# A change to a kernel

A Trainium2 kernel in Tile. Each change is traced through the code before it is run; then its result is given, and at the end why.

## The inputs

From the reference program:

~~~python
D_MODEL = 1024
BATCH = 1
SEQ = 256
DEPTH = 2
ATTN_HEADS = 8
ATTN_HEAD_DIM = 64
ATTN_WIDTH = ATTN_HEADS * ATTN_HEAD_DIM
MOBA_BLOCK = 256
MOBA_TOPK = 3
Q_CHUNK = 16
SGU_GROUPS = 8
SGU_WIDTH = 512
SGU_GROUP_DIM = SGU_WIDTH // SGU_GROUPS
SGU_CHUNK = 128
SSM_WIDTH = 512
SSM_GROUP_DIM = 16
SSM_GROUPS = SSM_WIDTH // SSM_GROUP_DIM
SSM_STATE = 64
N_BRANCHES = 3
OFF_K = ATTN_WIDTH
OFF_V = 2 * ATTN_WIDTH
OFF_SGU = 3 * ATTN_WIDTH
OFF_SSM = OFF_SGU + 2 * SGU_WIDTH
OFF_GATE = OFF_SSM + SSM_WIDTH
IN_COLS = OFF_GATE + N_BRANCHES * D_MODEL
D_FF_DENSE = 2816
N_EXPERTS = 8
TOP_K = 2
D_FF_EXPERT = 3584
N_DENSE = (DEPTH + 1) // 2
N_MOE = DEPTH // 2
DN_ALPHA = (2.0 * DEPTH) ** 0.25
DN_BETA = (8.0 * DEPTH) ** -0.25
LN_EPS = 1e-5
kernel_name = 'hybrid_moba_sgu_s5_moe_deepnorm'
~~~

The reference program's inputs, by name, type and shape:

~~~text
x: float32 [1, 256, 1024]
w_in: float32 [2, 1024, 6144]
gate_bias: float32 [2, 3, 1024]
sgu_ws: float32 [2, 8, 128, 128]
sgu_bias: float32 [2, 8, 128]
sgu_ln_g: float32 [2, 8, 64]
sgu_ln_b: float32 [2, 8, 64]
ssm_lam_re: float32 [2, 32, 64]
ssm_lam_im: float32 [2, 32, 64]
ssm_log_dt: float32 [2, 32]
ssm_b_re: float32 [2, 32, 64, 16]
ssm_b_im: float32 [2, 32, 64, 16]
ssm_c_re: float32 [2, 32, 16, 64]
ssm_c_im: float32 [2, 32, 16, 64]
ssm_d: float32 [2, 512]
ssm_w_glu: float32 [2, 512, 512]
ssm_b_glu: float32 [2, 512]
p_attn: float32 [2, 512, 1024]
p_sgu: float32 [2, 512, 1024]
p_ssm: float32 [2, 512, 1024]
w_out: float32 [2, 1024, 1024]
ln1_g: float32 [2, 1024]
ln1_b: float32 [2, 1024]
ffn_w_gate: float32 [1, 1024, 2816]
ffn_w_up: float32 [1, 1024, 2816]
ffn_w_down: float32 [1, 2816, 1024]
moe_router: float32 [1, 1024, 8]
moe_router_bias: float32 [1, 8]
moe_w_gate: float32 [1, 8, 1024, 3584]
moe_w_up: float32 [1, 8, 1024, 3584]
moe_w_down: float32 [1, 8, 3584, 1024]
ln2_g: float32 [2, 1024]
ln2_b: float32 [2, 1024]
~~~

## The kernel

This version passes the check below. Parts that the changes do not touch are left out, as marked.

~~~python
import contextlib
import itertools
import math
import numpy as np
import concourse.bass as bass
import concourse.tile as tile
from concourse import mybir
F32 = mybir.dt.float32
F32R = mybir.dt.float32r
I32 = mybir.dt.int32
BF16 = mybir.dt.bfloat16
AF = mybir.ActivationFunctionType
OP = mybir.AluOpType
AX = mybir.AxisListType
PSUM = bass.MemoryType.PSUM
# ... lines 16 to 18 left out
NE = 8
ALPHA = (2.0 * L) ** 0.25
EPS = 1e-5
MAGIC = 12582912.0
# ... lines 23 to 32 stand in the diff
C_N = 192
def host_layouts(i):
    f = {k: np.asarray(v) for k, v in i.items()}
    ca = np.ascontiguousarray
# ... lines 37 to 59 left out
    c = np.zeros((128, C_N), np.float32)
# ... lines 61 to 69 left out
    o["cst"] = c
# ... lines 71 to 92 left out
class Unit:
    def __init__(self, src, mm, after=None, us=2.57, cost=0.0, of=None):
        self.src, self.mm, self.after, self.us, self.cost, self.of = src, mm, after, us, cost, of
        self.load = None
        self.pre, self.before, self.flush, self.bar, self.look, self.hl = (), [], False, False, LOOK, None
        self.raw = None
class Side:
    def __init__(self):
        self.lanes, self.hold, self.turn, self.done = {}, {}, 0, set()
    def add(self, lane, name, gen):
        self.lanes.setdefault(lane, []).append((name, gen))
        self.hold.setdefault(lane, 0.0)
    def _step(self, lane):
        q = self.lanes[lane]
# ... lines 107 to 113 left out
        if c < 0:
            self.hold[lane] = -c
# ... lines 116 to 128 left out
    def finish(self, name):
        lane = next((k for k, q in self.lanes.items() if any(n == name for n, _ in q)), None)
        n = 0
        while lane is not None and name not in self.done:
            if self.lanes.get("P"):
                self._step("P")
            self._step(lane)
            n += 1
            assert n < 10000, name
class K:
    def __init__(self, nc, tc, a, ctx):
        self.nc, self.tc, self.a = nc, tc, a
        e = ctx.enter_context
        self.cp = e(tc.tile_pool(name="cp", bufs=1))
        self.wp = e(tc.tile_pool(name="wp", bufs=WB))
        self.side = Side()
# ... lines 145 to 151 stand in the diff
    def big(self, name):
        return self.wx.tile([128, 2048], F32, tag="wx", name=name)
    def mm(self, name):
        return self.mp.tile([128, 512], F32, tag="mm", name=name)
    def ax(self, name):
        return self.axp.tile([128, 512], F32, tag="ax", name=name)
    def hl(self, h, l, src, scale=None):
        if scale is None:
            self.nc.scalar.activation(h, src, AF.Copy)
            self.nc.vector.tensor_tensor(l, src, h.bitcast(F32), op=OP.subtract)
# ... lines 162 to 168 stand in the diff
                at = src() if callable(src) and not box else src
                if not box and fine:
                    w = self.wp.tile([128, 2048], F32, tag="wf", name=nm)
                    box.extend(w[:, 1024 * i:1024 * i + 1024] for i in range(2))
                if fine:
                    self.nc.sync.dma_start(box[j], src[:, 1024 * j:1024 * j + 1024])
                elif not box:
                    kind = "w" if self.cycle is None else self.next_kind()
                    if kind == "g":
                        if len(self.ring) < 2 * PG:
                            self.ring.extend(self.g4(nm) for _ in range(2))
                        else:
# ... lines 181 to 201 stand in the diff
        self.nxt += 1
        if u.raw:
            u.hl = tuple(src() for src in u.raw)
        elif u.of is None and u.hl is None:
# ... lines 206 to 208 left out
    def stream(self, units, rate):
        late, credit = None, 0.0
        self.units, self.nxt = units, 0
        for i, u in enumerate(units):
            credit = min(credit + u.us * rate(i), 3.0)
            if u.flush:
                if late is not None:
                    late()
                    late = None
                for f in u.before:
# ... lines 219 to 223 left out
            if late is not None and u.pre:
                late()
                late = None
            for name in u.pre:
                self.side.finish(name)
            for f in () if u.flush else u.before:
                f()
            u.mm(*(u.of or u).hl)
            if late is not None:
# ... lines 233 to 235 left out
            credit -= self.side.advance(credit, u.us)
        if late is not None:
            late()
    def prod_st(self, o, wh, wl, nk, ncol, c0, xh, xl, t=slice(0, 256)):
        mm = self.nc.tensor.matmul
        for k in range(nk):
            s = slice(k * ncol + c0, k * ncol + c0 + 128)
            x = slice(k * 256 + t.start, k * 256 + t.stop)
            mm(o, wh[:, s], xh[:, x], start=k == 0, stop=False)
            mm(o, wh[:, s], xl[:, x], start=False, stop=False)
            mm(o, wl[:, s], xh[:, x], start=False, stop=k == nk - 1)
    def prod_mv(self, o, xh, xl, xs, wh, wl, ws, first, last):
        mm = self.nc.tensor.matmul
        n = len(xs)
        for k in range(n):
            mm(o, xh[:, xs[k]], wh[:, ws[k]], start=first and k == 0, stop=False)
            mm(o, xh[:, xs[k]], wl[:, ws[k]], start=False, stop=False)
            mm(o, xl[:, xs[k]], wh[:, ws[k]], start=False, stop=last and k == n - 1)
    def st_units(self, src, nm, after):
        out = []
        for h in range(2):
            qs = self.halves(src[h], nm)
            box = []
            for j in range(2):
                def mm(wh, wl, j=j, box=box):
                    if j == 0:
                        box.append(self.mm(nm))
                    self.prod_st(box[0][:, 256 * j:256 * j + 256], wh, wl, 8, 128, 0, self.XTH, self.XTL)
# ... lines 264 to 267 left out
    def mv_units(self, blocks, xh, xl, by_quarter=False):
        first, second = [], []
        for src, nm, after in blocks:
            qs = [q for h in range(2) for q in self.halves(src[h], nm, by_quarter and not (first or h))]
            ps = {}
            for c, out in ((0, first), (1, second)):
                for q in range(4):
                    def mm(wh, wl, c=c, q=q, nm=nm, ps=ps):
                        if q == 0:
                            ps[c] = self.mm(nm)
                        xs = []
                        for k in (2 * q, 2 * q + 1):
                            x_h, c0 = xh(k)
                            x_l, _ = xl(k)
                            xs.append(slice(c0 + 128 * c, c0 + 128 * c + 128))
                        ws = [slice(0, 512), slice(512, 1024)]
                        self.prod_mv(ps[c], x_h, x_l, xs, wh, wl, ws, q == 0, q == 3)
# ... lines 285 to 287 left out
                    out.append(Unit(qs[q], mm, aft if q == 3 else None, us=1.29, of=of))
        if by_quarter:
            return [u for pair in zip(first, second) for u in pair]
        return first + second
    def consts(self):
        nc, cp, a = self.nc, self.cp, self.a
        G = nc.gpsimd
        cst = cp.tile([128, C_N], F32, name="cst")
        G.dma_start(cst, a["cst"])
        self.cst = cst
        ones = cp.tile([128, 128], F32, name="ones")
        G.memset(ones, 1.0)
        self.ones = ones
        ident = cp.tile([128, 128], F32, name="ident")
        G.affine_select(out=ident, in_=ones, pattern=[[-1, 128]], compare_op=OP.is_equal,
                        fill=0.0, base=0, channel_multiplier=1)
        self.ident = ident
        mask = cp.tile([128, 384], F32, name="mask")
        G.memset(mask, 0.0)
        for o in (0, 256):
            G.affine_select(out=mask[:, o:o + 128], in_=mask[:, o:o + 128], pattern=[[-1, 128]],
                            compare_op=OP.is_ge, fill=-1e30, base=0, channel_multiplier=1)
        self.mask = mask
        self.mhalf = cp.tile([128, 1], F32, name="mhalf")
        G.memset(self.mhalf, -0.5)
        s0, s1 = self.big("S0"), self.big("S1")
        self.SB = s0[:, 0:1024]
        self.SC = [s0[:, 1024:2048], s1[:, 0:1024]]
        self.ST = [s1[:, 1024:1536], s1[:, 1536:2048]]
        for t in (s0, s1):
            G.memset(t, 0.0)
        self.hb = cp.tile([128, 56], F32, name="hb")
        G.tensor_scalar(self.hb, cst[:, C_GB:C_GB + 56], 0.5, None, op0=OP.mult)
    def s5_tiny(self):
        nc, cp = self.nc, self.cp
        V = nc.vector
        n = [0, 0]
        tn = self.g4("tn")
        def t(k=None):
            n[0] += 1
            if k is not None and not isinstance(k, str):
                return k
            if k:
                return cp.tile([128, 32], F32, name=k)
            j = 32 * (n[0] % 24)
            return tn[:, j:j + 32]
        rden, dt, r, rm1, cs, sn, cm1 = (tn[:, 32 * j:32 * j + 32] for j in range(24, 31))
        def tt(x, y, op, out=None):
            out = t(out)
            V.tensor_tensor(out, x, y, op=op)
# ... lines 338 to 349 left out
        A, M, S = OP.add, OP.mult, OP.subtract
        def exp_(x, e=None, em1=None):
            y = ts(x, -87.0, 88.0, OP.max, OP.min)
            k = ts(y, 1.0 / math.log(2.0), MAGIC, M, A)
            k = ts(k, -MAGIC, 0.0, A, A)
            f = stt(k, -0.693359375, y, M, A)
            f = stt(k, 0.00021219444170128554, f, M, A)
            p = ts(f, EXP_C[5], 0.0, M, A)
            yield cost()
            for c in (EXP_C[4], EXP_C[3], EXP_C[2], EXP_C[1]):
                p = stt(p, c, f, A, M)
            f2 = tt(f, f, M)
            q = stt(p, EXP_C[0], f2, A, M)
            q = tt(q, f, A)
            yield cost()
            s = t()
            V.tensor_scalar(s.bitcast(I32), k, 127.0, 8388608.0, op0=A, op1=M)
            qs = tt(q, s, M)
            tt(qs, s, A, out=e)
            if em1 is not None:
                stt(s, -1.0, qs, A, A, out=em1)
        lre = self.cst[:, C_LRE:C_LRE + 32]
        lim = self.cst[:, C_LIM:C_LIM + 32]
# ... lines 373 to 375 left out
        nc.vector.tensor_tensor(den, den, rden, op=A)
        nc.vector.reciprocal(rden, den)
        yield from exp_(self.cst[:, C_LDT:C_LDT + 32], dt)
# ... lines 379 to 382 left out
        k = ts(th, 1.0 / (2 * math.pi), MAGIC, M, A)
        k = ts(k, -MAGIC, 0.0, A, A)
        ph = stt(k, -6.28125, th, M, A)
        ph = stt(k, -0.0019350051879882812, ph, M, A)
        ph = stt(k, -3.019916050561733e-07, ph, M, A)
        yield cost()
        x = ts(ph, 0.5, 0.0, M, A)
        x2 = tt(x, x, M)
        p = ts(x2, SIN_C[4], 0.0, M, A)
        for c in SIN_C[3::-1]:
            p = stt(p, c, x2, A, M)
        yield cost()
        s = stt(p, 1.0, x, A, M)
        p = ts(x2, COS_C[5], 0.0, M, A)
        for c in COS_C[4::-1]:
            p = stt(p, c, x2, A, M)
        yield cost()
        stt(s, -2.0, s, M, M, out=cm1)
        ts(cm1, 1.0, 0.0, A, A, out=cs)
        ts(stt(p, 1.0, s, A, M), 2.0, 0.0, M, A, out=sn)
        self.LT = [cp.tile([128, 4, 32], F32, name=f"LT{i}") for i in range(2)]
        self.GT = [cp.tile([128, 4, 32], F32, name=f"GT{i}") for i in range(2)]
        def cmul(x_, y_, o=(None, None)):
            re = tt(tt(x_[0], y_[0], M), tt(x_[1], y_[1], M), S, out=o[0])
            im = tt(tt(x_[0], y_[1], M), tt(x_[1], y_[0], M), A, out=o[1])
            return re, im
        def unit(z, o=(None, None)):
            f = tt(tt(z[0], z[0], M), tt(z[1], z[1], M), A)
            f = ts(f, -0.5, 1.5, M, A)
            return tt(z[0], f, M, out=o[0]), tt(z[1], f, M, out=o[1])
        lt = lambda k: (self.LT[0][:, k], self.LT[1][:, k])
        gt = lambda m: (self.GT[0][:, m], self.GT[1][:, m])
        l1 = tt(r, cs, M, out=lt(0)[0]), tt(r, sn, M, out=lt(0)[1])
        ar = tt(tt(r, cm1, M), rm1, A)
        nlim = ts(lim, -1.0, 0.0, M, A)
# ... lines 418 to 440 left out
    def s5(self, l):
# ... lines 442 to 458 left out
        for g in range(2):
# ... lines 460 to 467 left out
            nc.scalar.activation(yc5[:, :, :, 2 * g:2 * g + 2], p4.rearrange("p l b c -> p b c l"), AF.Copy)
# ... lines 469 to 471 left out
        self.hl(h0, l0, yc)
        self.gin = (h0, l0)
        yield 1.0
    def s5_tables(self, l):
        G = self.nc.gpsimd
# ... lines 477 to 498 left out
    def s5_u(self, U):
        nc = self.nc
        u4 = self.uS.rearrange("p (b m c) -> p b m c", b=4, m=4)
        for g in range(2):
# ... lines 503 to 508 left out
            nc.scalar.activation(U[:, 512 * g:512 * g + 512], pu, AF.Copy)
            yield 0.1
    def s5_prep(self, l, spill):
        par = self.s5par.pop(l)
        for b in range(4):
# ... lines 514 to 516 left out
            if spill:
                for o, t in zip(self.s5_parts(b), (bt, self.SC[b % 2], self.ST[b % 2])):
# ... lines 519 to 524 left out
    def s5_reload(self, l):
        for b in range(4):
# ... lines 527 to 529 left out
            for o, t in zip(self.s5_parts(b), (bt, self.SC[b % 2], self.ST[b % 2])):
# ... lines 531 to 536 left out
    def s5_block(self, l, b, bc):
# ... lines 538 to 566 left out
        cp4 = self.sp.tile([128, 3, 4, 32], F32, tag="cpad", name="cpad", bufs=1)
# ... lines 568 to 572 left out
        d = self.cst[:, C_D + 16 * l + 4 * b:C_D + 16 * l + 4 * b + 4, None]
        nc.gpsimd.tensor_tensor(cp4[:, 2], self.ident[:, None, 96:128].to_broadcast([128, 4, 32]),
                                d.to_broadcast([128, 4, 32]), op=OP.mult)
        yield from cm(self.SB, self.GT, bre, bim, False)
        yield -2.5
        bt = self.g4("bt")
        for i in range(2):
            pt = self.ax("pt")
            for j in range(4):
                s = slice(512 * i + 128 * j, 512 * i + 128 * j + 128)
                nc.tensor.transpose(pt[:, 128 * j:128 * j + 128], self.SB[:, s], self.ident)
            nc.scalar.activation(bt[:, 512 * i:512 * i + 512], pt, AF.Copy)
            yield 0.1
        yield from cm(SC, self.LT, cre, cim, True)
# ... lines 587 to 595 left out
        nc.scalar.activation(t4[:, :, 3], kk3, AF.Copy)
        for lo in range(3):
            for m in range(lo + 1):
                s = 3 - lo + m
                nc.scalar.activation(t4[32 * m:32 * m + 32, :, lo], kk3[32 * s:32 * s + 32], AF.Copy)
        yield 0.1
        return bt
    def s5_scan(self, l, b, ct, st):
# ... lines 604 to 618 left out
        nc.scalar.activation(vt[:, 512:1024], pp, AF.Copy)
# ... lines 620 to 644 left out
        py = self.ax("py")
# ... lines 646 to 652 left out
        nc.scalar.activation(U4[:, :, b], py[:, 0:256].rearrange("p (a c) -> p a c", a=4), AF.Copy)
        yield 0.1
        self.scanned[l] = b + 1
    def sgu(self, l):
        nc = self.nc
        V, G = nc.vector, nc.gpsimd
# ... lines 659 to 661 left out
        G.affine_select(out=w3, in_=w3, pattern=[[0, 8], [1, 128]], compare_op=OP.is_ge, fill=0.0,
                        base=0, channel_multiplier=-1)
# ... lines 664 to 710 left out
    def sgu_loads(self, l):
        G = self.nc.gpsimd
# ... lines 713 to 718 left out
    def attention(self, l):
# ... lines 720 to 725 left out
        for hp in range(4):
# ... lines 727 to 759 left out
            for e in range(2):
                pt = self.ax("ptr")
# ... lines 762 to 778 left out
    def ln_params(self, l, n, last=False):
        if last:
            t = self.big("lnp")
            g, b = t[:, 0:1024], t[:, 1024:2048]
        else:
            g, b = self.g4("lng"), self.g4("lnb")
        for t, i in ((g, 2 * n), (b, 2 * n + 1)):
            self.nc.gpsimd.dma_start(t, self.a["ln"][l, i:i + 1, :].to_broadcast([128, 1024]))
        self.gb = (g, b)
    def stats(self, st, z, h):
        self.nc.vector.bn_stats(st[:, h], z[:, 512 * h:512 * h + 512])
    def ln(self, z, out, st):
        nc = self.nc
        V, G = nc.vector, nc.gpsimd
# ... lines 793 to 801 left out
    def x_transpose(self, c):
# ... lines 803 to 805 left out
        for g in range(2):
            pt = self.ax("xtp")
# ... lines 808 to 829 left out
    def mixer(self, l):
        nc, a = self.nc, self.a
        V = nc.vector
        side = self.side
        units = []
        xt = lambda t: (lambda k: (t, 256 * k))
        def to(name, fn, done=None):
# ... lines 837 to 905 left out
        for j2 in range(2):
# ... lines 907 to 912 left out
            def after(j2=j2, box=box):
# ... lines 914 to 917 left out
                for t in range(2):
                    c = 48 + 4 * l + 2 * j2 + t
                    nc.scalar.activation(self.sg[:, 512 * j2 + 256 * t:512 * j2 + 256 * t + 256],
                                         box[0][:, 256 * t:256 * t + 256], AF.Tanh, bias=self.hb[:, c:c + 1],
                                         scale=0.5)
                V.scalar_tensor_tensor(self.sg[:, s], self.sg[:, s], 1.0, self.yc[:, s], op0=OP.add, op1=OP.mult)
                self.hl(self.yg[0][:, s], self.yg[1][:, s], self.sg[:, s], scale=0.5)
# ... lines 925 to 930 left out
        def merged(h):
            mh.append(self.g4(f"mh{h}", F32R))
            ml.append(self.g4(f"ml{h}", F32R))
            self.hl(mh[h], ml[h], self.mg[h], scale=0.5)
        def wo_pre():
            self.ln_params(l, 0)
# ... lines 937 to 952 left out
        wo[2].before.append(wo_pre)
        wo[13].before.append(lambda: self.x_transpose(0))
        if l == 1:
            self.r0 = self.route(0)
            for i in (14, 15):
                wo[i].before.append(lambda: next(self.r0))
        units += wo
        units[20].before.append(lambda: self.sgu_loads(l))
        return units
    def ffn(self, l):
# ... lines 963 to 965 left out
        units = []
# ... lines 967 to 974 left out
        def turn(c):
# ... lines 976 to 978 left out
            pt = self.ax("fpt")
            for j in range(4):
                nc.tensor.transpose(pt[:, 128 * j:128 * j + 128], sgs[c][:, 128 * j:128 * j + 128], self.ident)
            h, lo = (z[0].rearrange("p (k t) -> p k t", k=4)[:, :, 128 * c:128 * c + 128] for z in (hth, htl))
            self.hl(h, lo, pt.rearrange("p (k t) -> p k t", k=4))
# ... lines 984 to 986 left out
        units[7].before.append(lambda: self.x_transpose(1))
        units[11].before.append(lambda: turn(0))
        def gu(i):
            out = []
            qs = self.halves(a["ffn_gu"][i - 4], "fw")
            box = []
            for n in range(2):
                def mm(wh, wl, n=n):
                    if n == 0:
                        box.append(self.mm("f"))
                    self.prod_st(box[0][:, 256 * n:256 * n + 256], wh, wl, 8, 128, 0, self.XTH, self.XTL)
                def after():
# ... lines 999 to 1005 left out
                    self.hl(hth[i // 4][:, s], htl[i // 4][:, s], sg)
# ... lines 1007 to 1010 left out
        units[18].before.append(lambda: turn(1))
        ps = {}
        self.z = [None, None]
        def d_mm(wh, wl, k, c):
            if k == 0 and c == 0:
                self.ln_params(l, 1)
# ... lines 1017 to 1020 left out
            for h in range(2):
                x = slice(256 * (k % 4) + 128 * c, 256 * (k % 4) + 128 * c + 128)
                self.prod_mv(ps[c, h], hth[k // 4], htl[k // 4], [x], wh, wl, [slice(512 * h, 512 * h + 512)],
# ... lines 1024 to 1029 left out
        for i in range(11):
            qs = self.halves(a["ffn_d"][i], "fd")
            for j in range(2):
                k = 2 * i + j
                if k < 16:
                    def mm(wh, wl, k=k):
                        for c in range(2):
                            d_mm(wh, wl, k, c)
                    units.append(Unit(qs[j], mm))
                else:
                    u = Unit(qs[j], lambda wh, wl, k=k: d_mm(wh, wl, k, 0),
                             (lambda: d_after(0)) if k == 21 else None, us=1.29)
                    units.append(u)
                    tail.append(Unit(None, lambda wh, wl, k=k: d_mm(wh, wl, k, 1),
                                     (lambda: d_after(1)) if k == 21 else None, us=1.29, of=u))
        tail[4].before.append(lambda: self.x_transpose(0))
        units += tail
        for i, u in enumerate(units[-18:]):
            u.look = LOOK + min(FL, 1 + i // 2)
        return units
    def route(self, c):
        nc = self.nc
        V, cp = nc.vector, self.cp
        if c == 0:
            T3 = lambda n: cp.tile([128, 2, 8], F32, name=n)
            self.lg, self.rank, self.sel, self.pos, self.rtmp = (T3(n) for n in ("lg", "rank", "sel", "pos", "rtmp"))
            self.selb = cp.tile([128, 2, 8], BF16, name="selb")
# ... lines 1057 to 1060 left out
        for k in range(8):
            x = slice(256 * k + 128 * c, 256 * k + 128 * c + 128)
            w = slice(16 * k, 16 * k + 16)
            mm(ps[0:16, 0:128], self.rhl[:, w], self.XTH[:, x], start=k == 0, stop=False)
            mm(ps[0:16, 0:128], self.rhl[:, w], self.XTL[:, x], start=False, stop=k == 7)
# ... lines 1066 to 1083 left out
        mm(pp[:, 0:8], self.before, self.selb[:, c], start=True, stop=c == 0)
# ... lines 1085 to 1088 left out
    def counts(self):
        nc = self.nc
        V, G = nc.vector, nc.gpsimd
        at = itertools.count(768, 8)
        self.small = lambda: self.rc[:, (o := next(at)):o + 8]
        self.rankof, self.number, self.first, self.cnt = (self.small() for _ in range(4))
        G.iota(self.number, pattern=[[1, 8]], base=0, channel_multiplier=0, allow_small_or_imprecise_dtypes=True)
        r3 = self.rankof.rearrange("p (a b) -> p a b", b=2)
        for j, base in ((0, 0), (1, 4)):
            G.iota(r3[:, :, j], pattern=[[1, 4]], base=base, channel_multiplier=0,
# ... lines 1099 to 1105 left out
    def sort_experts(self):
        V, cp = self.nc.vector, self.cp
        key, rank, idx = (self.small() for _ in range(3))
        gt, eq = (z.rearrange("p c e f -> p (c e f)")[:, 0:64].rearrange("p (e f) -> p e f", e=8) for z in self.cmp)
        self.turn = self.rc[:, 960:1024].rearrange("p (s e) -> p s e", e=8)
        self.posp, self.wep = (self.rc[:, o:o + 16].rearrange("p (c s) -> p c s", c=2) for o in (928, 944))
        self.idx = cp.tile([128, 8], I32, name="idxi")
        V.tensor_tensor(key, self.cnt, self.first, op=OP.add)
        me = key[:, :, None].to_broadcast([128, 8, 8])
        ot = key[:, None, :].to_broadcast([128, 8, 8])
        V.tensor_tensor(eq, ot, me, op=OP.is_equal)
        V.tensor_tensor(gt, ot, me, op=OP.is_gt)
        V.tensor_tensor(eq, eq, self.lt8, op=OP.mult)
        V.tensor_tensor(gt, gt, eq, op=OP.add)
        yield 1.0
        V.tensor_reduce(rank, gt, axis=AX.X, op=OP.add)
        self.by_count = rank
        V.tensor_tensor(self.turn, rank[:, None, :].to_broadcast([128, 8, 8]),
                        self.rankof[:, :, None].to_broadcast([128, 8, 8]), op=OP.is_equal)
        V.tensor_tensor(gt, self.turn, self.number[:, None, :].to_broadcast([128, 8, 8]), op=OP.mult)
        V.tensor_reduce(idx, gt, axis=AX.X, op=OP.add)
        V.tensor_copy(self.idx, idx)
        yield 1.0
        yield from self.by_turn(self.posp, self.pos)
# ... lines 1130 to 1136 left out
    def route_weights(self):
        yield -20.0
        nc = self.nc
        V, cp = nc.vector, self.cp
        T3 = lambda n: cp.tile([128, 2, 8], F32, name=n)
        t1, t2, self.we = T3("top1"), T3("top2"), T3("we")
        lg, tmp, sel = self.lg, self.rtmp, self.sel
        vv = cp.tile([128, 4, 2], F32, name="vv")
        V.tensor_scalar(t1, self.rank, 0.0, None, op0=OP.is_equal)
        V.tensor_tensor(t2, sel, t1, op=OP.subtract)
        V.tensor_tensor(tmp, lg, t1, op=OP.mult)
        V.tensor_reduce(vv[:, 0], tmp, axis=AX.X, op=OP.add)
        yield 0.8
        V.tensor_tensor(tmp, lg, t2, op=OP.mult)
        V.tensor_reduce(vv[:, 1], tmp, axis=AX.X, op=OP.add)
        V.tensor_tensor(vv[:, 1], vv[:, 1], vv[:, 0], op=OP.subtract)
        nc.scalar.activation(vv[:, 2], vv[:, 1], AF.Exp)
        yield 0.8
        V.tensor_scalar(vv[:, 3], vv[:, 2], 1.0, None, op0=OP.add)
        V.reciprocal(vv[:, 3], vv[:, 3])
        V.tensor_tensor(vv[:, 2], vv[:, 2], vv[:, 3], op=OP.mult)
        V.tensor_tensor(t1, t1, vv[:, 3, :, None].to_broadcast([128, 2, 8]), op=OP.mult)
        V.tensor_tensor(t2, t2, vv[:, 2, :, None].to_broadcast([128, 2, 8]), op=OP.mult)
        V.tensor_tensor(self.we, t1, t2, op=OP.add)
        yield 1.0
        yield from self.by_turn(self.wep, self.we)
        for c in range(2):
            V.tensor_scalar(self.sum[c], self.X[c], ALPHA, None, op0=OP.mult)
            yield 0.6
        cap, left = self.small(), self.small()
        V.tensor_scalar(cap, self.by_count, 3.5, -64.0, op0=OP.is_gt, op1=OP.mult)
        V.tensor_scalar(cap, cap, 128.0, None, op0=OP.add)
        V.tensor_tensor(left, self.cnt, cap, op=OP.subtract)
        V.tensor_tensor(self.pos, self.pos, cap[:, None, :].to_broadcast([128, 2, 8]), op=OP.subtract)
        mx = cp.tile([128, 1], F32, name="mx")
        V.tensor_reduce(mx, left, axis=AX.X, op=OP.max)
        V.tensor_scalar(mx, mx, 128.0, None, op0=OP.add)
        self.most = cp.tile([128, 1], I32, name="most")
        V.tensor_copy(self.most, mx)
        yield 1.0
        yield -6.0
    def route_consts(self):
        nc = self.nc
        G, cp = nc.gpsimd, self.cp
        rc = self.g4("rc")
        rt = rc[:, 704:768]
        self.cmp = [rc[:, o:o + 128].rearrange("p (c e f) -> p c e f", c=2, e=8) for o in (448, 576)]
        self.l16 = cp.tile([128, 16], F32, name="l16")
        self.lT = rc[0:16, 768:1024].rearrange("p (c t) -> p c t", c=2)
        G.dma_start(rt, self.a["rt"])
        self.rb = cp.tile([16, 1], F32, name="rb")
        G.memset(self.rb, 0.0)
        G.dma_start(self.rb[0:8], self.a["rb"])
        self.rhl = cp.tile([128, 128], F32R, name="rhl")
        r4 = self.rhl.rearrange("p (k j e) -> p k j e", k=8, j=2)
        self.hl(r4[:, :, 0], r4[:, :, 1], rt.rearrange("p (k e) -> p k e", k=8))
        self.lt8 = rc[:, 384:448].rearrange("p (e f) -> p e f", e=8)
        G.memset(self.lt8, 1.0)
        G.affine_select(out=self.lt8, in_=self.lt8, pattern=[[1, 8], [-1, 8]], compare_op=OP.is_gt, fill=0.0,
                        base=0, channel_multiplier=0)
        before = rc[:, 0:128]
        G.affine_select(out=before, in_=self.ones, pattern=[[1, 128]], compare_op=OP.is_gt, fill=0.0, base=0,
                        channel_multiplier=-1)
        self.before, self.one16 = (cp.tile([128, 128], BF16, name=n) for n in ("before", "one16"))
        G.tensor_copy(self.before, before)
        G.tensor_copy(self.one16, self.ones)
        self.slots = rc[:, 128:256]
        G.iota(self.slots, pattern=[[1, 128]], base=0, channel_multiplier=0, allow_small_or_imprecise_dtypes=True)
        self.slots2 = rc[:, 0:128]
        for h in range(2):
            G.iota(self.slots2[:, 64 * h:64 * h + 64], pattern=[[1, 64]], base=0, channel_multiplier=0,
                   allow_small_or_imprecise_dtypes=True)
        self.rc = rc
    def gather(self, e, base, short=False):
        nc = self.nc
        V = nc.vector
        n = 64 if short else 128
        pe = self.mo.tile([128, 2, 128], F32, tag="pe", name="pe")
        for c in range(2):
            V.tensor_scalar(pe[:, c], self.slots2 if short else self.slots, self.place[:, c, e:e + 1], None,
# ... lines 1217 to 1223 stand in the diff
                k = 512 // n * g + j
                for c in range(2):
                    nc.tensor.matmul(ps[:, n * j:n * j + n], self.X[c][:, 128 * k:128 * k + 128], pe[:, c, 0:n],
                                     start=c == 0, stop=c == 1)
            s = slice(512 * g, 512 * g + 512)
            if short:
                nc.scalar.activation(xe[0][:, s], ps, AF.Copy)
            else:
                self.hl(xe[0][:, s], xe[1][:, s], ps)
            yield 0.6
            yield -2.6
        self.xe[base, e] = xe
        self.pe[base, e] = pe
    def combine(self, e, base):
        nc = self.nc
        pe = self.pe.pop((base, e))
        ps = self.ax("ppt")
        for c in range(2):
            nc.tensor.transpose(ps[:, 128 * c:128 * c + 128], pe[:, c], self.ident)
        for c in range(2):
            nc.tensor.matmul(ps[:, 256:257], pe[:, c], self.share[:, c, e:e + 1], start=c == 0, stop=c == 1)
        pt = self.mo.tile([128, 256], F32R, tag="pt", name="pt")
        nc.scalar.activation(pt, ps[:, 0:256], AF.Copy)
        ws = self.mo.tile([128, 1], F32, tag="ws", name="ws")
        nc.scalar.activation(ws, ps[:, 256:257], AF.Copy)
        self.back[base, e] = pt, ws
        yield 0.1
    def source(self, nm, base, e, f, h, static):
        if static:
            if base == 0 and (nm, e, f, h) in self.kept:
                return self.kept[nm, e, f, h]
            return self.halves(self.a[nm][e, f, h], nm)
        def at():
            if e not in self.regs:
                self.side.finish("sort")
                self.regs[e] = self.nc.sync.value_load(self.idx[0:1, e:e + 1], min_val=0, max_val=NE - 1)
            return self.a[nm][bass.ds(self.regs[e], 1), f, h].rearrange("a p c -> p (a c)")
        return self.halves(at, nm)
    def experts(self, base, turns):
        nc = self.nc
# ... lines 1264 to 1275 stand in the diff
            qs = quarters(nm, e, f)
            box = []
            for q in range(4):
                def mm(wh, wl, q=q):
                    if n == 0 and q == 0:
                        follow(e, f)
                    if q == 0:
                        box.append(self.mm(nm))
                    x = self.xe[base, e]
                    xs = [slice(128 * k, 128 * k + 128) for k in (2 * q, 2 * q + 1)]
                    self.prod_mv(box[0], x[0], x[1], xs, wh, wl, [slice(0, 512), slice(512, 1024)], q == 0, q == 3)
                def after():
                    if n == 0:
                        hs = self.mo.tile([128, 512], F32, tag="hs", name="hs")
# ... lines 1290 to 1295 left out
            if f == 0 and n == 0 and e > 0:
                out[0].pre = (f"ga{base}{e}",)
            return out
        def up_short(e, f):
# ... lines 1300 to 1302 left out
            for q in range(4):
                def mm(wg, wu, q=q):
# ... lines 1305 to 1307 left out
                    x = self.xe[base, e]
# ... lines 1309 to 1313 left out
                def after():
                    hs = self.mo.tile([128, 512], F32, tag="hs", name="hs")
# ... lines 1316 to 1321 left out
            if f == 0 and e > 0:
                out[0].pre = (f"ga{base}{e}",)
            return out
        def turn(e, f):
            pt = self.ax("pht")
            if turns[e]:
# ... lines 1328 to 1336 stand in the diff
            t = self.g4("thl", F32R)
            thd[e, f] = t
            self.hl(t[:, 0:512], t[:, 512:1024], pt)
        def down(e, f):
            out = []
            last = (e, f) == blocks[-1]
            qs = quarters("moe_d", e, f)
            for q in range(4):
                def mm(wh, wl, q=q):
                    if last and q == 2:
                        return
                    if q == 0 and f == 0:
                        acc[e] = [self.da.tile([128, 512], F32, tag=f"da{h}", name=f"da{h}") for h in range(2)]
                    t = thd[e, f]
                    todo = [(q, wh, wl)]
                    if last and q == 3:
                        todo.insert(0, (2, *out[2].hl))
                    for h in range(2):
                        for q_, wh_, wl_ in todo:
                            self.prod_mv(acc[e][h], t[:, 0:512], t[:, 512:1024], [slice(128 * q_, 128 * q_ + 128)],
                                         wh_, wl_, [slice(512 * h, 512 * h + 512)], f == 0 and q_ == 0,
# ... lines 1358 to 1364 stand in the diff
                end = (lambda: finish(e)) if f == 6 and q == 3 else None
                if turns[e]:
                    u = Unit(None, mm_short, end, us=0.87)
# ... lines 1368 to 1371 left out
            if f == 6:
                out[0].pre = (f"cb{base}{e}",)
            return out
        def finish(e):
# ... lines 1376 to 1382 stand in the diff
                p = blocks[i - 1]
                g[2].before.append(lambda p=p: turn(*p))
                g += down(*p)
            units += g
        p = blocks[-1]
        d = down(*p)
        units[-4].flush = True
        units[-2].before.append(lambda: turn(*p))
# ... lines 1391 to 1397 stand in the diff
        nc = self.nc
        V = nc.vector
        ys = []
        for h in range(2):
            if last:
                y = self.g4("y")[:, 0:512]
                nc.scalar.activation(y, acc[h], AF.Copy, scale=ws)
                ys.append((y,))
            else:
                y = self.g4("y", F32R)
                yh, yl = y[:, 0:512], y[:, 512:1024]
                nc.scalar.activation(yh, acc[h], AF.Copy, scale=ws)
                V.scalar_tensor_tensor(yl, acc[h], ws, yh.bitcast(F32), op0=OP.mult, op1=OP.subtract)
# ... lines 1411 to 1413 left out
        if last:
            pt = pt.bitcast(F32)
        for c in range(2):
            for h in range(2):
                ps = self.ax("psc")
                for i, y in enumerate(ys[h]):
                    nc.tensor.matmul(ps, pt[:, 128 * c:128 * c + 128], y, start=i == 0, stop=i == len(ys[h]) - 1)
                s = slice(512 * h, 512 * h + 512)
                V.tensor_tensor(self.sum[c][:, s], self.sum[c][:, s], ps, op=OP.add)
                if last:
# ... lines 1424 to 1426 left out
    def scatter_short(self, acc, pt, ws, last):
        nc = self.nc
        V = nc.vector
        if last:
            ys = (self.g4("y")[:, 0:512],)
            nc.scalar.activation(ys[0], acc, AF.Copy, scale=ws)
            pt = pt.bitcast(F32)
        else:
            y = self.g4("y", F32R)
            ys = (y[:, 0:512], y[:, 512:1024])
            nc.scalar.activation(ys[0], acc, AF.Copy, scale=ws)
            V.scalar_tensor_tensor(ys[1], acc, ws, ys[0].bitcast(F32), op0=OP.mult, op1=OP.subtract)
            yield 0.6
            yield -2.6
        for c in range(2):
            ps = [self.ax("psc") for _ in range(2)]
            for i, y in enumerate(ys):
                for h in range(2):
                    r = slice(64 * h, 64 * h + 64)
                    nc.tensor.matmul(ps[h], pt[r, 128 * c:128 * c + 128], y[r], start=i == 0, stop=i == len(ys) - 1)
            for h in range(2):
                s = slice(512 * h, 512 * h + 512)
                V.tensor_tensor(self.sum[c][:, s], self.sum[c][:, s], ps[h], op=OP.add)
                if last:
# ... lines 1451 to 1453 left out
    def preload(self, n, m):
        up = lambda f: [(nm, 0, f, h) for nm in ("moe_g", "moe_u") for h in range(2)]
        keys = up(0) + up(1) + [("moe_d", 0, 0, h) for h in range(2)] + up(2)
        for k in keys[n:m]:
            self.kept[k] = self.halves(self.a[k[0]][k[1:]], k[0])
            self.kept[k][0]()
    def moe_start(self, dense):
# ... lines 1461 to 1463 left out
        self.preload(2 + WB, 2 + WB + PG)
        self.x_transpose(1)
        for _ in self.route(1):
            pass
        self.place = self.pos
# ... lines 1469 to 1474 stand in the diff
        self.sp = self.mo
# ... lines 1476 to 1483 stand in the diff
                ahead()
# ... lines 1485 to 1501 stand in the diff
                self.side.finish(name)
    def run(self):
        nc, tc = self.nc, self.tc
        side = self.side
        self.scr, self.xe, self.pe, self.back = {}, {}, {}, {}
        self.scr["x"] = nc.dram_tensor("scr_x", (2, 128, 1024), F32, kind="Internal").ap()
        self.scr["s5"] = nc.dram_tensor("scr_s5", (4, 128, 2560), F32, kind="Internal").ap()
# ... lines 1509 to 1519 stand in the diff
        xT = self.wp.tile([128, 2048], F32, tag="wf", name="xT")
        m0, f0, m1 = self.mixer(0), self.ffn(0), self.mixer(1)
        for i, s in enumerate((slice(0, 512), slice(512, 1024), slice(1024, 2048))):
            u = m0[2 * i]
            nc.sync.dma_start(xT[:, s], self.a["xT"][:, s])
            if i < 2:
                u.load = u.src()
            def split(s=s):
                self.hl(self.XTH[:, s], self.XTL[:, s], xT[:, s])
            if i:
                m0[i].before.append(split)
# ... lines 1531 to 1539 left out
        def start(u, lane, name, gen):
            u.before.append(lambda: side.add(lane, name, gen))
# ... lines 1542 to 1544 left out
        start(m0[16], "A", "s50", self.s5(0))
        f0[8].before.append(lambda: self.s5_load(1))
# ... lines 1547 to 1549 left out
        start(m1[0], "A", "s51", self.s5(1))
        def rate(i):
            return BM if i < n0 else BF if i < n1 else BM
        def preload():
            self.next_kind_start()
            self.preload(0, 2 + WB)
        m1[-10].before.append(preload)
# ... lines 1557 to 1564 stand in the diff
            u.hl = hl
        self.stream(units, lambda i: BE)
        self.drain()
        most = nc.values_load(self.most[0:1, 0:1], min_val=0, max_val=2 * T)
# ... lines 1569 to 1577 stand in the diff
            o = self.g4(f"out{c}")
            self.ln(self.sum[c], o, self.sst[c])
            for h in range(2):
                s = slice(512 * h, 512 * h + 512)
                nc.sync.dma_start(self.a["out"][128 * c:128 * c + 128, s], o[:, s])
    def use(self, name, what):
        setattr(self, name, getattr(self, what))
        return
        yield
# ... lines 1587 to 1599 left out
~~~

## The check

Each version is built for the chip and then run in the instruction-level simulator with its race detector on. The run must end, and the outputs must be finite and agree with the reference within bounds. A version can fail by a data race, a semaphore race, a deadlock, NaN or inf, wrong values, a read of memory that it has not written, or a refusal by the build. The simulator fills memory that was never written with NaN and refuses most reads of bytes that still belong to an earlier tile. Tile gives a tile its slot at its first write; tiles of one tag take their slots in the order in which the code first writes them, while other ready work may be reordered; a deadlock over slots is found when the kernel is built.

## Change 1, to the kernel above

~~~diff
--- before.py
+++ after.py
@@ -23,10 +23,11 @@
 EXP_C = [0.5, 0.16666667, 0.041666456, 0.008333297, 0.0013934545, 0.00019900444]
 SIN_C = [-0.16666667, 0.008333333, -0.00019841085, 2.7536312e-06, -2.4076657e-08]
 COS_C = [-0.5, 0.041666668, -0.0013888887, 2.4801291e-05, -2.753417e-07, 2.004074e-09]
-WB, GB, PG = 5, 29, 6
+WB, GB, PG = 5, 29, 7
 LOOK, FL, EL, GF = 3, 5, 3, 4
 GP = 4
 WL = 3
+AHEAD = 2
 BM, BF, BE = 1.4, 1.0, 1.3
 PRIO = "ACPB"
 C_LRE, C_LIM, C_LDT, C_D, C_GB, C_BG, C_SG = 0, 32, 64, 96, 128, 176, 184
@@ -145,7 +146,7 @@
         self.have = set()
         self.ctx = ctx
         self.st = [None, None]
-        self.cycle, self.ring, self.last, self.regs = None, [], False, {}
+        self.cycle, self.ring, self.regs = None, [], {}
         e(tc.manual_schedule())
     def g4(self, name, dt=F32):
         return self.gp.tile([128, 1024], dt, tag="g4", name=name)
@@ -162,7 +163,7 @@
         else:
             self.nc.scalar.activation(h, src, AF.Copy, scale=scale)
             self.nc.vector.scalar_tensor_tensor(l, src, scale, h.bitcast(F32), op0=OP.mult, op1=OP.subtract)
-    def halves(self, src, nm, fine=False, cut=False):
+    def halves(self, src, nm, fine=False):
         box = []
         def quarter(j):
             def get():
@@ -181,21 +182,20 @@
                             self.ring = self.ring[2:] + self.ring[:2]
                         box.extend(self.ring[-2:])
                         for i in range(2):
-                            self.nc.sync.dma_start(box[i], at[:, 1024 * i:1024 * i + 1024])
+                            self.nc.sync.dma_start(box[i].bitcast(F32R), at[:, 1024 * i:1024 * i + 1024].bitcast(F32R))
                     else:
                         w = self.big(nm) if kind == "x" else self.wp.tile([128, 2048], F32, tag="wf", name=nm)
                         box.extend(w[:, 1024 * i:1024 * i + 1024] for i in range(2))
-                        if cut:
-                            for i in range(2):
-                                self.nc.sync.dma_start(box[i], at[:, 1024 * i:1024 * i + 1024])
+                        if self.cycle is None:
+                            self.nc.sync.dma_start(w, at)
                         else:
-                            self.nc.sync.dma_start(w, at)
+                            self.nc.sync.dma_start(w.bitcast(F32R), at.bitcast(F32R))
                 return box[j]
             return get
         return quarter(0), quarter(1)
     def split(self, u):
         src = u.load or u.src()
-        u.hl = (self.g4("wh", F32R), self.g4("wl", F32R))
+        u.hl = (self.g4("wh", F32R), src.bitcast(F32R) if self.cycle is not None else self.g4("wl", F32R))
         self.hl(*u.hl, src)
     def split_next(self):
         u = self.units[self.nxt]
@@ -1217,7 +1217,11 @@
                             op0=OP.is_equal)
         yield 0.3
         yield -1.3
-        xe = [self.g4("xes")] if short else [self.g4("xeh", F32R), self.g4("xel", F32R)]
+        if short:
+            self.xes = self.xes[::-1]
+            xe = self.xes[:1]
+        else:
+            xe = [self.g4("xeh", F32R), self.g4("xel", F32R)]
         for g in range(n // 64):
             ps = self.ax("pxe")
             for j in range(512 // n):
@@ -1264,12 +1268,18 @@
         V = nc.vector
         acc, hsd, thd = {}, {}, {}
         ordered = any(turns)
+        streams = [[e for e, t in enumerate(turns) if t == short] for short in (False, True)]
+        blocks = [[(e, f) for e in z for f in range(7)] for z in streams]
+        blocks = blocks[0][:AHEAD] + [z for p in itertools.zip_longest(blocks[0][AHEAD:], blocks[1]) for z in p if z]
+        later = {z: y for s in streams for z, y in zip(s, s[1:])}
         def quarters(nm, e, f):
             return [q for h in range(2) for q in self.source(nm, base, e, f, h, e == 0 or not ordered)]
         def follow(e, f):
-            if f == GF and e + 1 < len(turns):
-                self.side.add("A", f"ga{base}{e + 1}", self.gather(e + 1, base, turns[e + 1]))
-                self.side.add("A", f"cb{base}{e + 1}", self.combine(e + 1, base))
+            if f == 1:
+                self.side.add("A", f"cb{base}{e}", self.combine(e, base))
+            if f == GF and e in later:
+                n = later[e]
+                self.side.add("A", f"ga{base}{n}", self.gather(n, base, turns[n]))
         def up(e, f, n):
             out = []
             nm = ("moe_g", "moe_u")[n]
@@ -1328,9 +1338,9 @@
                 for j in range(4):
                     nc.tensor.transpose(pt[:, 64 * j:64 * j + 64], hsd[e, f][64:128, 128 * j:128 * j + 128],
                                         self.ident[64:128, 64:128])
-                t = self.g4("ht")
+                t = self.mo.tile([128, 256], F32, tag="ht", bufs=1, name="ht")
                 thd[e, f] = t
-                nc.scalar.activation(t[:, 0:256], pt[:, 0:256], AF.Copy)
+                nc.scalar.activation(t, pt[:, 0:256], AF.Copy)
                 return
             for j in range(4):
                 nc.tensor.transpose(pt[:, 128 * j:128 * j + 128], hsd[e, f][:, 128 * j:128 * j + 128], self.ident)
@@ -1358,7 +1368,7 @@
                                          f == 6 and q_ == 3)
                 def mm_short(w, q=q):
                     if q == 0 and f == 0:
-                        acc[e] = self.da.tile([128, 512], F32, tag="da0", name="da0")
+                        acc[e] = self.da.tile([128, 512], F32, tag="das", name="das")
                     for h in range(2):
                         nc.tensor.matmul(acc[e][64 * h:64 * h + 64], thd[e, f][:, 64 * q:64 * q + 64],
                                          w[:, 512 * h:512 * h + 512], start=f == 0 and q == 0, stop=f == 6 and q == 3)
@@ -1376,7 +1386,6 @@
             put = self.scatter_short if turns[e] else self.scatter
             self.side.add("A", f"sc{base}{e}", put(acc[e], *self.back.pop((base, e)), e == len(turns) - 1))
         units = []
-        blocks = [(e, f) for e in range(len(turns)) for f in range(7)]
         for i, (e, f) in enumerate(blocks):
             g = up_short(e, f) if turns[e] else up(e, f, 0) + up(e, f, 1)
             if i:
@@ -1391,7 +1400,7 @@
         for u in units + d:
             u.look = EL
         if base == 0:
-            units[-48 if not ordered else -36].before.append(self.last_params)
+            d[0].before.append(lambda: self.ln_params(1, 1, True))
         units[0].flush = True
         return units + d
     def scatter(self, acc, pt, ws, last):
@@ -1469,6 +1478,7 @@
         self.counts()
         dense.close()
         e = self.ctx.enter_context
+        self.mp = e(self.tc.tile_pool(name="mp2", bufs=3, space=PSUM, reuse_waits="tile"))
         self.axp = e(self.tc.tile_pool(name="ax2", bufs=2, space=PSUM, reuse_waits="tile"))
         self.da = e(self.tc.tile_pool(name="da", bufs=1, space=PSUM, reuse_waits="tile"))
         self.mo = e(self.tc.tile_pool(name="mo", bufs=2, reuse_waits="tile"))
@@ -1476,8 +1486,9 @@
         self.ahead = []
         def ahead():
             q = [q for h in range(2) for q in self.kept["moe_g", 0, 0, h]][len(self.ahead)]
-            hl = (self.g4("wh", F32R), self.g4("wl", F32R))
-            self.hl(*hl, q())
+            src = q()
+            hl = (self.g4("wh", F32R), src.bitcast(F32R))
+            self.hl(*hl, src)
             self.ahead.append(hl)
         for i, _ in enumerate(self.gather(0, 0)):
             if i in (1, 3):
@@ -1485,17 +1496,16 @@
         ahead()
         ahead()
         self.sum = [self.g4(f"sum{c}") for c in range(2)]
+        xes = self.g4("xes")
+        self.xes = [xes[:, 0:512], xes[:, 512:1024]]
         self.sst = [self.cp.tile([128, 2, 6], F32, name=f"sst{c}") for c in range(2)]
     def next_kind_start(self):
         self.cycle = []
         self.kept = {}
     def next_kind(self):
         if not self.cycle:
-            self.cycle = list("xx" + "w" * WB + "g" * PG + "x" + "x" * (not self.last))
+            self.cycle = list("xx" + "w" * WB + "g" * PG + "xx")
         return self.cycle.pop(0)
-    def last_params(self):
-        self.last = True
-        self.ln_params(1, 1, True)
     def drain(self):
         for q in self.side.lanes.values():
             for name, _ in list(q):
@@ -1509,11 +1519,11 @@
         self.xd = self.a["xt"]
         self.X = [None, None]
         e = self.ctx.enter_context
-        self.mp = e(tc.tile_pool(name="mp", bufs=4, space=PSUM))
         self.gp = e(tc.tile_pool(name="gp", bufs=GB))
         self.wx = e(tc.tile_pool(name="wx", bufs=4))
         dense = contextlib.ExitStack()
         d = dense.enter_context
+        self.mp = d(tc.tile_pool(name="mp", bufs=4, space=PSUM))
         self.axp = d(tc.tile_pool(name="ax", bufs=4, space=PSUM))
         self.sp = d(tc.tile_pool(name="sp", bufs=2))
         self.XTH, self.XTL = self.big("XTH").bitcast(F32R), self.big("XTL").bitcast(F32R)
@@ -1557,8 +1567,9 @@
         self.stream(m0 + f0 + m1, rate)
         self.drain()
         self.moe_start(dense)
-        for lane in (("sort", self.sort_experts()), ("places", self.use("place", "posp")), ("we", self.route_weights()),
-                     ("shares", self.use("share", "wep")), ("cb00", self.combine(0, 0))):
+        for lane in (("sort", self.sort_experts()), ("places", self.use("place", "posp")),
+                     ("ga01", self.gather(1, 0, True)), ("we", self.route_weights()),
+                     ("shares", self.use("share", "wep"))):
             side.add("A", *lane)
         units = self.experts(0, [e % 2 == 1 for e in range(NE)])
         for u, hl in zip(units, self.ahead):
@@ -1569,9 +1580,8 @@
         self.cycle = None
         with tc.If(most > 128):
             self.place, self.share = self.pos, self.we
-            for g in (self.gather(0, 1), self.combine(0, 1)):
-                for _ in g:
-                    pass
+            for _ in self.gather(0, 1):
+                pass
             self.stream(self.experts(1, [False] * NE), lambda i: BE)
             self.drain()
         for c in range(2):
~~~

### Trace

1. The hunks, in order.
- `PG` 6 to 7 (ring of g4 weight tiles 12 to 14), new `AHEAD = 2`; `self.last` removed.
- `halves`: `cut` removed; weight DMAs with `cycle` set move F32R views on both sides.
- `split`: with `cycle` set, the low half is written in place into `src`.
- `gather`: short `xe` comes from two swapped halves `self.xes`.
- `experts`: new `streams`, `blocks`, `later`; `follow` adds `cb` at f==1, `ga` of the stream's next expert at f==GF.
- `turn`: `ht` in `mo`, [128,256], bufs=1.
- `mm_short`: PSUM tag `das`.
- `ln_params(1, 1, True)` moved to `d[0].before`.
- `moe_start`: PSUM pool `mp2` (3); `ahead` splits in place; `xes` tile.
- `next_kind`: always ends "xx".
- `run`: `mp` joins `dense`; lane A gains `ga01`, loses `cb00`; the `If` loses `combine(0, 1)`.

2. PSUM banks. The Trainium skill, "PSUM — Partial Sum Buffer", gives 8 banks of 2 KiB per partition. Dense: mp 4 + ax 4 = 8. After `dense.close()`: mp2 3 + ax2 2 + da0, da1, das 3 = 8. It fits. An `mm` tile lives for four units plus the late `after`; three slots cover g, u and the next block.

3. Block order, base 0. `streams` = [0,2,4,6], [1,3,5,7]; 28 blocks each. `blocks`: (0,0),(0,1),(0,2),(1,0),(0,3),(1,1),(0,4),(1,2),(0,5),(1,3),(0,6),(1,4),(2,0),(1,5),(2,1),(1,6),(2,2),(3,0)... ending (6,6),(7,4),(7,5),(7,6). `blocks[-1]` = (7,6), and `e == len(turns) - 1` still marks the last scatter. Base 1: the second stream is empty, `zip_longest` pads with None, `if z` drops it; order unchanged.

4. Are accumulators shared between open groups? Long experts use da0/da1, short ones das, each a full bank. Expert 2's first `down` comes one block after `finish(0)`; its write waits on sc00's reads of `acc`, with `flush` and `late` lines partly left out. In das the two `start=True` matmuls cover partitions 0:64 and 64:128, different quadrants, so neither clears the other's bits.

5. `ht`, bufs=1. `turn(1,0)` is in `g[2].before` of block (0,3), and `down(1,0)` follows in the same `g`. `turn(1,1)` comes two blocks later. At the tail, down(7,5) is emitted before `turn(7,6)` at `units[-2]`? `units` ends with up_short(7,6) (4 units) then down(7,5) (4 units). So `units[-2]` is down(7,5), q=2, and `turn(7,6)` is emitted before mm_short q=2 and q=3 of (7,5).

6. Following step 5. `turn(7,6)` makes a new `ht` tile; its first write, `nc.scalar.activation(t, pt[:, 0:256], AF.Copy)`, needs the only slot. The slot's holder `thd[7,5]` is still read by `nc.tensor.matmul(acc[e]..., thd[e, f][:, 64 * q:64 * q + 64], ...)` for q=2, 3. On TensorE the order is: transposes into `pt`, then q=2, q=3. The transposes need only an `ax` slot and `hsd[7,6]`, not `ht`. Those matmuls need `thd[7,5]` and raw weights (`u.raw`, DMA on sync, no ScalarE split). So q=2, 3 run, release the slot, and the ScalarE copy proceeds. A cycle needs q=2/3 to wait on ScalarE work queued behind the copy; `mm_short` has no such operand. An `ax` allocation between them could wait on `pht`, but two slots exist and the scatter of expert 5 is long past; `cb07` was added at f==1. The suspicion closes, provided `manual_schedule()` accepts a write emitted before the release; the Trainium skill does not say.

7. Writers before readers. `ga01` sits on lane A after `places`, so `self.place` is `posp` when it runs. `self.xes` is set in `moe_start`, before. Swap: ga01 gets xes[512:1024], ga03 gets xes[0:512], ga05 the first again. ga05 is added at (3,4), after the last read of `xe[0,1]` at up(1,6). Short gather: `range(64 // 64)` gives g=0, columns 0:512, the size of a half. `out[0].pre = ga0e` finishes each gather before its reader. `cb00` is added at (0,1), behind `shares`, so `self.share` is set. That `up_short` calls `follow` is in lines left out.

8. `pe`, `mo` bufs=2. Lane order: pe0, pe1 (ga01), cb00, cb01 (added at (1,1), index 5), ga02 (added at (0,4), index 6), ga03 (index 11), cb02 (index 14), cb03 (index 19), ga04 (index 20). At most two are alive; each new `pe` follows the combine that frees its slot. `pt`, `ws`: cb00, cb01 take both slots; cb02 (index 14) follows sc00, added after down(0,6) at index 11; cb03 follows sc01 (index 16). The lane is a queue, so these hold.

9. In-place split: `activation(h, src)` then `tensor_tensor(l, src, h.bitcast(F32), subtract)` with `l` = `src.bitcast(F32R)`. Output and input cover identical addresses, and `tensor_tensor` has no 2-port mode. The DMA is F32R to F32R, no cast, legal on sync. Each quarter is split once (`of is None`). Should a mixer unit still be split after `preload` (`m1[-10]`), it would see `cycle` set; a load issued earlier as plain F32 would then be overwritten as F32R by VectorE before the matmul reads it. Any builder check on that provenance cannot be read from the printed lines.

10. Weight buffer lifetime. The raw buffer now lives until the matmul. "g" ring tiles are rewritten under the same name; Tile tracks those write-after-read dependences, but only in emission order. The cycle holds 2+5+7+2 = 16 halves, look-ahead `EL` = 3 units, so a ring tile is reloaded long after its matmul is emitted. `preload` keeps 2+5+7 = 14 keys of 4+4+2+4 = 14: all taken, kinds xx, 5 w, 7 g, no reuse. In the new order (0,0),(0,1),(0,2) come first and consume them.

11. g4 slots, 29. Held: ring 14, rc, X 2, sum 2, xes 1 = 20; xeh/xel up to 4 = 24; `thl` 1; `wh` up to 4; total 29, with `y` 2 after xe of the old expert is freed. Peak while two xe pairs live (from (0,4) to (0,6)), with alternate short blocks needing no `wh`. Against the old version, at base 0: +2 ring, a second long `xe` pair, `xes` now one lasting tile, minus up to 4 `wl`, minus `ht`. The margin is thin but not worse. At `moe_start`: four `wh` ahead instead of eight tiles.

12. `wx`, 4 slots, S0, S1 then XTH, XTL freed. `lnp` is first written at `d[0]`, held through the `If`. No load remains after `d[0]` (look 3 fetches the second half of moe_d one unit before it), and the last two halves, the closing "xx", leave two of the four slots, one of them for `lnp`. Inside the `If`, `cycle` is None, so weights use `wf` and `wl` tiles. The cycle's "xx...xx" puts four x in a row across the wrap, four slots, each freed by its matmuls. It closes.

13. SBUF: `mo` gains 1 KiB for `ht`; `sp` is closed by then. Small growth.

14. Weighing. No fault is certain on the printed lines. The riskiest new access is the `ht` write in `turn(7,6)`, closed by `mm_short` reading only raw weights and `thd[7,5]`. Next are g4 slot pressure and the in-place F32R view, which could end in a deadlock or a refusal at build. The forecast is a pass.

Verdict before the run: it passes the check (chance of passing: 57 in 100).

### Result

The version was refused by the build.

~~~text
ValueError: only gpsimd can initiate dmas that cast (dtypes that differ, or float32r to float32r), but attempted to cast in_=AP(tensor=DRamTensorHandle(name='moe_g', shape=VecI64([8, 7, 2, 128, 2048]), dtype=dt.float32r, base_partition=0, manual_sbuf_range=None, manual_base_name=None, donated_from=None), offset=0, ap=[[2048, 128], [1, 2048]], const_val=None, runtime_checks=(), dep_tracking_offset=None) to out=AP(tensor=Tile(name='moe_g_7471', shape=VecI64([128, 2048]), dtype=dt.float32r, base_partition=0, manual_sbuf_range=None, manual_base_name=None, donated_from=None), offset=0, ap=[[2048, 128], [1, 2048]], const_val=None, runtime_checks=(), dep_tracking_offset=None)
  line 230, in stream: f()
  line 1565, in preload: self.preload(0, 2 + WB)
  line 1468, in preload: self.kept[k][0]()
  line 192, in get: self.nc.sync.dma_start(w.bitcast(F32R), at.bitcast(F32R))
~~~

## Trying a fix

The message says that only gpsimd may start a DMA that casts, and that float32r to float32r counts as a cast. It names a `moe_g` source and a [128, 2048] tile, reached through `preload`. There `next_kind_start` has set `cycle` to a list, the first kind is "x", and change 1's `self.nc.sync.dma_start(w.bitcast(F32R), at.bitcast(F32R))` runs. Step 9 wrongly called that form legal on sync. The "g" branch has the same slip. The repair must move the bits unconverted: both transfers need F32 on both sides. Moving them to gpsimd would be wrong where the cast rounds the weight, since `src` minus `h` would then lose the low half. The in-place `split` can stay: its subtract already writes through an F32R view.

~~~diff
--- before.py
+++ after.py
@@ -183,12 +183,9 @@
                         box.extend(self.ring[-2:])
                         for i in range(2):
-                            self.nc.sync.dma_start(box[i].bitcast(F32R), at[:, 1024 * i:1024 * i + 1024].bitcast(F32R))
+                            self.nc.sync.dma_start(box[i], at[:, 1024 * i:1024 * i + 1024])
                     else:
                         w = self.big(nm) if kind == "x" else self.wp.tile([128, 2048], F32, tag="wf", name=nm)
                         box.extend(w[:, 1024 * i:1024 * i + 1024] for i in range(2))
-                        if self.cycle is None:
-                            self.nc.sync.dma_start(w, at)
-                        else:
-                            self.nc.sync.dma_start(w.bitcast(F32R), at.bitcast(F32R))
+                        self.nc.sync.dma_start(w, at)
                 return box[j]
             return get
~~~

Both loads become plain F32 copies, which the earlier version already issued on sync, so this refusal ends. The bytes and tile counts stay as change 1 left them. The main risk is a build check on what feeds a float32r matmul: the weight tile now has an F32 DMA and an F32R subtract as writers. The slots of `g4` and the new block order have also not yet been reached by the build, and either could hide a deadlock. Chance of passing: 56 in 100.

The patched version was refused by the build.

~~~text
DOES NOT COMPILE: [INTERNAL_ERROR] [NCC_INLA001] Unhandled exception with message: === BIR verification failed ===
Reason: Instruction output is consumed by FP32r matmult I-7773 but is not rounded to FP32r
Instruction: I-7472
Opcode: DMACopy
Instruction Source: (DMACopy: I-7472)Source Kernel "kernel:"File "kernel.py",line 189
Output index: 0
Argument AP:
Access Pattern: [[2048,128],[1,2048]]
Offset: 0
Memory Location: {moe_g_7471}@SB<0,201856>(128x8192)#Internal DebugInfo: <moe_g_7471||[128, 2048]>
[cut]
~~~

### A second try, on top of the first

The first refusal is gone; the first try fell short because the in-place low half cannot stand on a plain load. The printed part names the DMA into `moe_g_7471` at line 189 as a DMACopy whose output a float32r matmul consumes unrounded; the rest is cut. Change 1 sets it off: `split` and `ahead` give the matmul `src.bitcast(F32R)`, the loaded tile itself. Sync may not load it as float32r, so the low half needs its own tile, written only by the subtract. That costs `g4` slots: four pairs 8, two `xe` pairs 4, `thl` 1, and `rc`, `X`, `sum`, `xes` 6 make 19. Of `GB` 29 that leaves 10, a ring of `PG` 5. The raise to 7 relied on the missing `wl` tiles, so it goes too.

~~~diff
--- before.py
+++ after.py
@@ -24,5 +24,5 @@
 SIN_C = [-0.16666667, 0.008333333, -0.00019841085, 2.7536312e-06, -2.4076657e-08]
 COS_C = [-0.5, 0.041666668, -0.0013888887, 2.4801291e-05, -2.753417e-07, 2.004074e-09]
-WB, GB, PG = 5, 29, 7
+WB, GB, PG = 5, 29, 5
 LOOK, FL, EL, GF = 3, 5, 3, 4
 GP = 4
@@ -193,5 +193,5 @@
     def split(self, u):
         src = u.load or u.src()
-        u.hl = (self.g4("wh", F32R), src.bitcast(F32R) if self.cycle is not None else self.g4("wl", F32R))
+        u.hl = (self.g4("wh", F32R), self.g4("wl", F32R))
         self.hl(*u.hl, src)
     def split_next(self):
@@ -1485,5 +1485,5 @@
             q = [q for h in range(2) for q in self.kept["moe_g", 0, 0, h]][len(self.ahead)]
             src = q()
-            hl = (self.g4("wh", F32R), src.bitcast(F32R))
+            hl = (self.g4("wh", F32R), self.g4("wl", F32R))
             self.hl(*hl, src)
             self.ahead.append(hl)
~~~

Loaded tiles then feed only F32 matmuls and the split, and both halves are written as float32r by compute engines, as before the change. `preload` now takes 2 + 5 + 5 = 12 of the 14 keys; the others load through the closing "xx". The count of 29 slots leaves no spare, and look-ahead in unprinted lines could exceed it. The new block order has not yet been simulated, so a deadlock or a race remains possible. Chance of passing: 66 in 100.

The patched version passed the check.

The pass confirms, for the check, the plain loads together with separate `wl` tiles; the patched version was not run on a chip. The patch cures the fault but gives up the in-place split and the larger ring: `PG` 5 makes 10 ring tiles, fewer than the 12 before the change. "The in-place `split` can stay" was false: the second build refused it. The slot count rests partly on left-out lines, for the look-ahead and for the pool of `X`, so the need for `PG` 5 is unproven.

## Why change 1 failed

Two rules decide the case. A DMA with a float32r destination counts as a cast even from a float32r source, and only GpSimd may issue a cast; the first message says so, and so does the Trainium skill, "DMA: Bandwidth & Descriptors", which has a float32r source read as float32.

The second message gives the other rule, for the weight load here: its output is consumed by a float32r matmul, so it must be written rounded to float32r. The in-place low half put the raw load among the writers of a matmul operand, and the later subtract into the same bytes did not satisfy the build.

On sync the two rules leave no dtype for that load: float32r is refused as a cast, and float32 is refused as unrounded. Before the change, sync moved plain F32, and `split` and `ahead` wrote both halves into `g4` tiles of their own, so no split weight's raw tile was a float32r operand.

On a chip. The build refuses this version, so no program exists and nothing reaches a chip.

The trace in hindsight. Step 9 went wrong at "The DMA is F32R to F32R, no cast, legal on sync." It assumed that equal dtypes on both sides mean a plain copy, although the skill page names a float32r destination as a cast. Step 14 was therefore false in saying "No fault is certain on the printed lines".

Step 9 also raised the right doubt about the provenance of a float32r operand, but only for the last mixer units. With the first try's plain loads, the in-place split put the same question to the weights that `preload` loads, and the second build refused one of those.

Step 11's sum adds up for the change as written (24 + `thl` 1 + `wh` 4 = 29), but it counts no `wl` tiles; with them the patched version needed a new count. Step 8's indices are right. Step 4 is a block short: `finish(0)` follows down(0,6), emitted at index 11, and down(2,0) is emitted at index 13, two blocks later; the refusal does not turn on it.

The `ht` concern of steps 5 and 6 is closed for the check: the patched version keeps those lines and passed. Step 6 named only the scatter of expert 5 and overlooked that of expert 6, which also takes `ax` tiles and is added after down(6,6), emitted two blocks before `turn(7,6)`.

To carry over. When a change adds `.bitcast(F32R)` to the destination of a `dma_start`, check the issuing engine: a float32r destination counts as a cast even from a float32r source, and only GpSimd may issue it. Then check every writer of a float32r matmul operand: a plain F32 load of a kernel input into the same bytes is refused as unrounded, even when a later instruction overwrites it as float32r.
